# A change to a kernel

A Trainium2 kernel in raw Bass. Each change is traced through the code before it is run; then its result is given, and at the end why.

## The inputs

From the reference program:

~~~python
D_MODEL = 1024
BATCH = 1
SEQ = 1024
DEPTH = 2
CHUNK = 64
N_META = 16
Q_BLOCK = 128
HEAD_DIM = 64
DIFF_WIDTH = D_MODEL // 2
FOX_WIDTH = D_MODEL - DIFF_WIDTH
DIFF_HEADS = DIFF_WIDTH // (2 * HEAD_DIM)
FOX_HEADS = FOX_WIDTH // HEAD_DIM
ROT_DIM = HEAD_DIM // 4
ROPE_THETA = 500000.0
RMS_EPS = 1e-6
SUBLN_EPS = 1e-5
COL_SIZES = (DIFF_WIDTH, DIFF_WIDTH, DIFF_WIDTH, DIFF_WIDTH,
             FOX_WIDTH, FOX_WIDTH, FOX_WIDTH, FOX_HEADS, FOX_WIDTH)
D_IN = 4 * DIFF_WIDTH + 4 * FOX_WIDTH + FOX_HEADS
DEPTH_2 = 1
CTX_LEN = 256
GRID_W = 64
RET_W = D_MODEL // 2
RET_HEADS = 4
RET_HEAD_DIM = RET_W // RET_HEADS
FOURIER_W = D_MODEL - RET_W
FOURIER_GROUPS = 4
FOURIER_GROUP_DIM = FOURIER_W // FOURIER_GROUPS
MIX_W = RET_W + FOURIER_W
IN_W = 4 * RET_W + FOURIER_W
D_FF = ((8 * D_MODEL // 3 + 127) // 128) * 128
CONV_WIDTH = 3
CHUNK_2 = 128
ROPE_BASE = 10000.0
NORM_EPS = 1e-6
N_MOD = 6
_drawn_inputs = setup_inputs
def setup_inputs(seed=0):
    out = dict(first_inputs(seed))
    for name, value in second_inputs(seed + 1).items():
        if name != "x":
            out[name + "_2"] = value
    return out
def setup_inputs(seed=0):
    import zlib
    import numpy as np
    out = dict(_drawn_inputs(seed))
    spreads = {}
    factors = {'forget_bias': 3.333, 'subln_gain': 5.236, 'conv_b_2': 5.707}
    for name, (base, spread) in spreads.items():
        noise = np.random.default_rng([zlib.crc32(name.encode()), seed]).standard_normal(out[name].shape)
        drawn = base * np.exp(spread * noise) if base else spread * noise
        out[name] = __import__('jax').numpy.asarray(drawn.astype(out[name].dtype))
    for name, factor in factors.items():
        out[name] = (out[name] * factor).astype(out[name].dtype)
    return out
~~~

## The kernel

This version passes the check below. Parts that the changes do not touch are left out, as marked.

~~~python
from contextlib import ExitStack
import numpy as np
import concourse.bass as bass
from concourse import mybir
F32 = mybir.dt.float32
F32R = mybir.dt.float32r
ALU = mybir.AluOpType
ACT = mybir.ActivationFunctionType
AX = mybir.AxisListType
SEQ = 1024
NM = 16
L = SEQ + NM
# ... lines 13 to 16 left out
LAM_INIT = [0.8 - 0.6 * float(np.exp(-0.3 * l)) for l in range(2)]
# ... lines 18 to 46 left out
    def take(self, key, freed_by, among, but=None):
        return self.hold(key, freed_by, min((b for b in among if b != but), key=lambda b: self.taken[b]))
    def hold(self, key, freed_by, b):
        before, self.freed[b] = self.freed[b], freed_by
# ... lines 51 to 62 left out
def build(nc, A, S, O):
    ctx = ExitStack()
    with ctx:
# ... lines 66 to 76 left out
        AH = sb("AH", [128, KT, L], F32R)
        AL = sb("AL", [128, KT, L], F32R)
# ... lines 79 to 83 left out
        SM = sb("SM", [128, 64])[:, :]
        COLS = sb("COLS", [128, 96])[:, :]
        with ExitStack() as first_block:
# ... lines 87 to 96 left out
            GT, OTt, TMP, FIN = (own(n, [128, L])[:, :] for n in ("GT", "OTt", "TMP", "FIN"))
# ... lines 98 to 104 left out
        HT = top[:, 0:8192].rearrange("p (a b) -> p a b", a=8)
# ... lines 106 to 109 left out
        HM = OTt[:, 0:1024]
        JK = TMP[:, 0:1024]
# ... lines 112 to 114 left out
        RSTD = SM[:, 8:26]
# ... lines 116 to 120 left out
        hs, os_, xs, ada, adap = S["hs"], S["os"], S["xs"], S["ada"], S["adap"]
# ... lines 122 to 152 left out
        LAT = [[Vf[:, 0:1024], Vf[:, 1024:2048]], [TMP[:, 0:1024], FIN[:, 0:1024]]]
# ... lines 154 to 189 left out
        PLAN, WI = [], {}
        def weight(key, src, split=True):
            WI[key] = len(PLAN)
            PLAN.append((src, split))
        def ada_weight(i):
            c, kk = i // 2, i % 2
            weight(("ada", i), A["w_ada_2"][0][512 * kk:512 * kk + 512, 256 * c:256 * c + 256].rearrange("(k p) n -> p k n", p=128), False)
# ... lines 197 to 237 left out
        SPLITS = [w for w, (_, split) in enumerate(PLAN) if split]
        TURN = {w: i for i, w in enumerate(SPLITS)}
        NEXT = {w: n for w, n in zip(SPLITS, SPLITS[1:])}
        def slot32(w):
            return w % 2
        def split_slot(w):
            return TURN[w] % 2
        BLOCKS = [[(6, 7), (4, 5), (2, 3), (0, 1), (8,)], [(6, 7), (4, 5), (2, 3), (0, 1)]]
        def width(j):
            return NM if j == 8 else NM + 128 * (j + 1)
        def region(j, m):
            if j == 7:
                return 1520 * m
            return 1536 * m + (240 if j == 3 else 0)
        def region_banks(j, m):
            a = region(j, m)
            return range(a // 512, (a + width(j) - 1) // 512 + 1)
        def parts(l, g, bi):
            blk = BLOCKS[l][bi]
            tiles = [8] if blk == (8,) else [8] + list(range(blk[1] + 1))
            return [tiles[0:1]] + [tiles[i:i + 2] for i in range(1, len(tiles), 2)]
        def maps(g):
            return range(2) if g >= 4 else range(1)
        TMP_FREED, P_SLOT, P_FREED, ST_SLOT, ST_FREED, PT_SLOT, PT_FREED, PT_SIDE, T2_SLOT = ({} for _ in range(9))
        def projections(l, g, kind):
            steps = [("split", NEXT[WI[l, g, kind]])]
            for ci in range(3):
                steps += chunk(g, kind, ci)
                if ci == 0 and (l, g, kind) in ADA_OF:
                    steps.append(("late", 1, ("ada", ADA_OF[l, g, kind])))
            if kind == "v":
                steps += [("late", 2 + 2 * quad, ("turn_v", g, quad)) for quad in range(3)]
            if kind == "f":
                steps += [("late", 2 + 5 * i, ("forget", i)) for i in range(4)]
            return steps
        def chunk(g, kind, ci):
            steps = [("unit", g, kind, ci, k) for k in range(KT)]
            if kind in "qk" and g < 4:
# ... lines 276 to 283 stand in the diff
            groups = [[] for _ in range(8)]
            now = [-1]
            def put(share, *step):
                if step[0] == "scores" and step[2] == 7:
                    now[0] += 1
                groups[now[0]].append((step, share))
            def w(j):
                return width(j) / 1040.0
            def js(g, bi):
                return [(g, j) for j in reversed(blocks[bi])]
            for gj in js(0, 0):
                put(6, "scores", *gj)
                put(3, "exp", *gj)
                put(3, "norm", *gj)
            for i, (g, bi) in enumerate(seq):
                new = js(*seq[i + 1]) if i + 1 < len(seq) else []
                if new:
                    put(1 + 2 * w(new[0][1]), "scores", *new[0])
                turns = [(m, n) for m in maps(g) for n in range(len(parts(l, g, bi)))]
                first_exp = 1 if g < 4 else len(parts(l, g, bi)) - 1
                for k, (m, n) in enumerate(turns):
                    put(3 if k == len(turns) - 1 else 1.5, "tr", g, bi, m, n)
                    if k == min(first_exp, len(turns) - 1) and new:
                        put(1, "exp", *new[0])
                if len(new) > 1:
                    put(1 + 3 * w(new[1][1]), "scores", *new[1])
                put(2, "av", g, bi)
                if new:
                    put(1, "norm", *new[0])
                if len(new) > 1:
                    put(2 * w(new[1][1]), "exp", *new[1])
                if bi == len(blocks) - 1:
                    if g < 4:
# ... lines 317 to 322 left out
        def attention_order(l):
            windows = [first_projections(l)] + [[st for g, kind in window for st in projections(l, g, kind)] for window in SLICES[1:]]
# ... lines 325 to 333 left out
            def unit(w):
                while w:
# ... lines 336 to 340 left out
                    if st[0] == "unit":
# ... lines 342 to 348 left out
            while unit(windows[0]):
                pass
            for g in range(8):
                w = windows[g + 1]
                total = sum(s for _, s in groups[g]) * (0.8 if g == 7 else 1.0)
                n_units = sum(1 for st in w if st[0] == "unit")
                given, shares, reloaded = 0, 0.0, 0
                for step, share in groups[g]:
                    if step[0] == "scores" and step[1] < 4 and ("rope_end", step[1], "k", 2) not in done:
                        flush(("rope_end", step[1], "k", 2))
                    if step[0] == "av" and ("turn_v", step[1], 2) not in done:
                        while w and w[0][0] == "unit" and w[0][2] == "v":
                            given += unit(w)
                        flush(("turn_v", step[1], 2))
                    if step == ("gate", 7):
                        while unit(w):
# ... lines 365 to 367 left out
                    while given < min(n_units, n_units * shares / total):
                        given += unit(w)
                    if g == 7 and not w and step[0] in ("tr", "av", "norm") and reloaded < 7:
                        steps.append(("reload", reloaded))
                        reloaded += 1
                while unit(w):
# ... lines 374 to 378 left out
        for l in range(2):
# ... lines 380 to 383 left out
            for st in STEPS[l]:
# ... lines 385 to 390 left out
                elif st[0] == "exp":
# ... lines 392 to 397 left out
                elif st[0] == "tr":
# ... lines 399 to 413 left out
                elif st[0] == "unit" and st[4] == 7:
# ... lines 415 to 418 left out
                elif st[0] == "rope":
# ... lines 420 to 429 left out
        squared, root, logged, rstd = count("squared"), count("root"), count("logged"), count("rstd")
        scaled, fill_tr, fill_hi, fill_lo, fill_tb = count("scaled"), count("fill_tr"), count("fill_hi"), count("fill_lo"), count("fill_tb")
        lat_hi = count("lat_hi")
        gemm_mm, proj_out = count("gemm_mm"), count("proj_out")
        ff, ff_exp = count("ff"), count("ff_exp")
        rope_mm, rope_sin, rope_cos, roped, qk_hi, qk_lo = (count("rope_mm"), count("rope_sin"), count("rope_cos"), count("roped"),
                                                            count("qk_hi"), count("qk_lo"))
# ... lines 437 to 476 left out
        def tr(e, out, in_):
# ... lines 478 to 481 left out
        def tensor_fill(e, tag, tiles, freed_by):
            for gi in range(0, len(tiles), 4):
                for k in range(KT):
# ... lines 485 to 488 left out
                    for i, x in enumerate(tiles[gi:gi + 4]):
# ... lines 490 to 492 left out
                        m = tr(e, bank(b)[:, o:o + r], x[:, 128 * k:128 * k + 128])
                        o += r
                    m.then_inc(*fill_tr.mark((tag, gi, k)))
        def tensor_norm_fill(e, l, p, among=range(8)):
            tiles = LAT[p % 2] if l == "lat" else [FFN_TILES[t] for t in PAIRS[p]] if l == "ffn" else [SCALED[l][t] for t in PAIRS[p]]
            for t in PAIRS[p]:
                e.wait_ge(*scaled.at((l, t)))
            for k in range(KT):
# ... lines 501 to 503 left out
                for i, x in enumerate(tiles):
                    r = x.shape[0]
                    m = tr(e, bank(b)[:, 128 * i:128 * i + r], x[:, 128 * k:128 * k + 128])
# ... lines 507 to 520 left out
        def tensor_attention(e, l):
# ... lines 522 to 527 left out
            def step_unit(g, kind, ci, k):
# ... lines 529 to 549 left out
            def step_fill(p):
                tensor_norm_fill(e, l, p)
            def step_ada(i):
                w = WI["ada", i]
                s = slot32(w)
                b = turn_bank(("ada", i), (ada_copied, i))
# ... lines 556 to 561 left out
            def step_rope(g, kind, ci):
# ... lines 563 to 566 left out
                b = turn_bank(("rope",) + key, (rope_sin, key))
                e.wait_ge(*proj_out.at(key))
                mm(e, bank(b)[:, 0:n], rotm, TMP[:, c:c + n], True, True).then_inc(*rope_mm.mark(key))
            def step_turn_v(g, quad):
# ... lines 571 to 573 left out
                for i, t in enumerate(range(4 * quad, min(4 * quad + 4, 9))):
                    cc, n = (NM + 128 * t, 128) if t < 8 else (0, NM)
                    m = tr(e, bank(b)[0:n, 128 * i:128 * i + 128], TMP[:, cc:cc + n])
# ... lines 577 to 629 left out
            def step_tr(g, bi, m, n):
# ... lines 631 to 638 left out
                for i, t in enumerate(part):
                    for jj, j in enumerate(blk):
# ... lines 641 to 644 left out
                        x = tr(e, bank(b)[0:kr, 256 * i + 128 * jj:256 * i + 128 * jj + rows], P[0:rows, P_SLOT[l, g, j, m], ka:ka + kr])
# ... lines 646 to 666 left out
            def step_fin2(g):
                for ci, (c, n) in enumerate(FIN_CH[l]):
                    b = turn_bank(("fin", l, g, ci), (fin_ms, (l, g, ci)))
                    e.wait_ge(*fin_sq.at((l, g)))
                    mm(e, bank(b)[:, 0:n], ones, FIN[:, c:c + n], True, True).then_inc(*fin_mm.mark((l, g, ci)))
            do = {"unit": step_unit, "fill": step_fill, "ada": step_ada, "rope": step_rope, "turn_v": step_turn_v, "scores": step_scores, "tr": step_tr,
                  "av": step_av, "fin2": step_fin2}
            for st in STEPS[l]:
                if st[0] in do:
                    do[st[0]](*st[1:])
# ... lines 677 to 750 left out
        def tensor_mixer(e):
# ... lines 752 to 756 left out
            def turn(h, what, half, after, src):
# ... lines 758 to 761 left out
                for i in range(4):
                    m = tr(e, bank(b)[:, 128 * i:128 * i + 128], src(i))
# ... lines 764 to 935 left out
        N_TILES = [HT[:, t, :] for t in range(8)] + [HM[0:NM, :]]
        FIN_CH = [CH, [(NM, 352), (NM + 352, 336), (NM + 688, 336)]]
        OUT_COLS = [[NM + 128 * t for t in range(8)] + [0], [NM + 128 * t for t in range(8)]]
        PAIRS = [(0, 1), (2, 3), (4, 5), (6, 7), (8,)]
        PAIR_ORDER = [4, 0, 1, 2, 3]
        PAIR_AT = [(2 * 128 * p + NM, 256) for p in range(4)] + [(0, NM)]
        SCALED = [N_TILES, [Vf[:, 0:1024], Vf[:, 1024:2048], GT[:, 0:1024], FIN[:, 0:1024]] * 2 + [N_TILES[8]]]
# ... lines 943 to 958 left out
        def scalar(e):
            done = [0]
            def split_to(w):
                while done[0] < len(SPLITS) and SPLITS[done[0]] <= w:
                    v = SPLITS[done[0]]
                    s, t = slot32(v), split_slot(v)
                    if done[0] >= 2:
                        c, k = W_OVER.get(SPLITS[done[0] - 2], (w_lo, v))
                        e.wait_ge(*c.at(k))
                    e.wait_ge(*w_in[s].at(v))
                    e.activation(WH[:, t, :], W32[:, s, :], ACT.Copy).then_inc(*w_hi.mark(v))
                    done[0] += 1
            def statistics(tag, tiles, ready, cols, junk):
                r = 128
                for i, x in enumerate(tiles):
                    r = x.shape[0]
                    for c, k in ready(i):
                        e.wait_ge(*c.at(k))
                    if squared.n:
                        e.wait_ge(squared.sem, squared.n)
                    e.activation(junk[0:r, :], x, ACT.Square, accum_out=cols[0:r, i:i + 1]).then_inc(*squared.mark((tag, i)))
                e.wait_ge(*squared.at((tag, len(tiles) - 1)))
                e.activation(cols[0:r, :], cols[0:r, :], ACT.Sqrt, scale=1.0 / D, bias=EPS[0:r, :]).then_inc(*root.mark(tag))
            def fill(tag, tiles, gain, bias=None, tb=None):
                at_, n = 0, 0
                for gi in range(0, len(tiles), 4):
                    tot = sum(rows for rows, _ in tiles[gi:gi + 4])
                    c = tiles[gi][1]
                    for k in range(KT):
                        b = banks.place.get((tag, gi, k), 0)
                        e.wait_ge(*fill_tr.at((tag, gi, k)))
                        if bias is None:
                            e.activation(AH[:, k, c:c + tot], bank(b)[:, 0:tot], ACT.Copy, scale=gain(k)).then_inc(*fill_hi.mark((tag, gi, k)))
                        else:
                            if n >= 2:
                                e.wait_ge(*fill_lo.at((tag, gi, k - 2) if k >= 2 else (tag, gi - 4, k + 6)))
                            e.activation(tb[:, n % 2, 0:tot], bank(b)[:, 0:tot], ACT.Identity, scale=gain(k), bias=bias(k)).then_inc(
                                *fill_tb.mark((tag, gi, k)))
                            n += 1
            def norm_stats(l, p):
                def ready(i):
                    t = PAIRS[p][i]
                    return [(x_in[p], PAIRS[p][-1])] if l == 0 else [(out_added, (("out", 0), 3, t // 2))]
                t0, n = PAIRS[p][0], len(PAIRS[p])
                statistics((l, p), [N_TILES[t] for t in PAIRS[p]], ready, RSTD[:, t0:t0 + n], JK)
            def norm_fill(l, p):
                c, n = PAIR_AT[p]
                for k in range(KT):
                    b = banks.place.get((l, p, k), 0)
# ... lines 1008 to 1013 stand in the diff
                        split_to(WI[l, 0, "k"])
                    if 1 <= i < 4:
                        norm_fill(l, PAIR_ORDER[i - 1])
            def attention(l):
                def qk_free(g, kind):
                    if g >= 2:
                        for m in range(2):
                            e.wait_ge(*score_mm[m].at((l, g - 2, BLOCKS[l][-1][0])))
                def step_split(w):
                    split_to(w)
                def step_fill(p):
                    norm_fill(l, p)
                def step_set_up():
                    e.wait_ge(*const_in[1].at("all"))
                    e.activation(eyer[:, :, :].rearrange("p a b -> p (a b)"), MASKF[:, 0:256], ACT.Copy)
                    e.activation(maskr[:, :, :].rearrange("p a b -> p (a b)"), MASKF[:, 256:640], ACT.Copy)
                    e.activation(selr[:, :, :].rearrange("p a b -> p (a b)"), SELF, ACT.Copy).then_inc(*const_split.mark(0))
                    e.wait_ge(*cs_in.at(0))
                    e.activation(CT, CS, ACT.Exp, scale=-1.0).then_inc(*lam_a.mark("cs"))
                    for i in range(2):
                        e.wait_ge(*lam_v.at((i, 1)))
                        e.activation(SM[:, 4:6], SM[:, 2:4], ACT.Exp).then_inc(*lam_a.mark(i))
                def step_forget(i):
                    if i == 0:
                        e.wait_ge(*ff.at((l, 1)))
                        e.activation(AF, AF, ACT.Exp, scale=-1.0).then_inc(*ff_exp.mark((l, 0)))
                    elif i == 1:
                        e.wait_ge(*ff.at((l, 4)))
                        e.activation(UF, UF, ACT.Ln).then_inc(*ff_exp.mark((l, 1)))
                    elif i == 2:
                        e.wait_ge(*ff.at((l, "sum")))
                        e.activation(C2[0:8, :], AF, ACT.Copy)
                        e.activation(C2[64:72, :], AF, ACT.Copy).then_inc(*ff_exp.mark((l, 2)))
                def step_unit(g, kind, ci, k):
# ... lines 1048 to 1074 left out
                def step_rope_end(g, kind, ci):
# ... lines 1076 to 1081 left out
                def step_exp(g, j):
# ... lines 1083 to 1090 left out
                            e.wait_ge(*NAMED[what].at(k))
                        e.activation(P[0:rows, P_SLOT[u], 0:W], PSf[0:rows, o:o + W], ACT.Exp, bias=st[:, 0:1], accum_out=st[:, 1:2]).then_inc(
                            *exped.mark(u))
                def step_tr(g, bi, m, n):
                    key = (l, g, bi, m, n)
                    if PT_SIDE[key] != "act":
                        return
                    b = banks.place.get(("pt",) + key, 0)
                    e.wait_ge(*pt_mm.at(key))
                    if PT_FREED[l, g, bi, m]:
                        what, k = PT_FREED[l, g, bi, m]
                        e.wait_ge(*NAMED[what].at(k))
                    o, i = pt_evac(l, g, bi, parts(l, g, bi)[n], PT_SLOT[l, g, bi, m], b)
                    e.activation(o, i, ACT.Copy).then_inc(*pt_act.mark(key))
                def step_fin1(g):
                    a = FIN_CH[l][0][0]
                    if g:
                        e.wait_ge(*fin.at((l, g - 1)))
                    e.wait_ge(*av_out.at((l, g, len(BLOCKS[l]) - 1)))
                    e.activation(FIN[:, a:L], OTt[:, a:L], ACT.Square).then_inc(*fin_sq.mark((l, g)))
                def step_fin2(g):
                    a = FIN_CH[l][0][0]
                    e.wait_ge(*fin_ms.at((l, g, 2)))
                    e.activation(FIN[:, a:L], FIN[:, a:L], ACT.Ln).then_inc(*fin_log.mark((l, g, 0)))
                    e.wait_ge(*fin_log.at((l, g, 0)))
                    e.activation(FIN[:, a:L], FIN[:, a:L], ACT.Exp, scale=-0.5).then_inc(*fin_log.mark((l, g, 1)))
                def step_reload(g):
                    c, n = (0, L) if l == 0 else (NM, SEQ)
                    if g == 0:
                        e.wait_ge(*gemm_mm.at((l, 7, "g", 2)))
                    if g < 7:
                        e.wait_ge(*o_in[g % 2].at((l, g)))
                    else:
# ... lines 1124 to 1130 stand in the diff
                        do[st[0]](*st[1:])
            def out_splits(name):
                for q in range(4):
                    if name == ("out", 1) and q == 1:
                        ctx_stats()
                        gates()
                    if name == ("out", 1) and q == 2:
                        e.wait_ge(*mod.at(2))
                        fill("ctx", [(128, 0), (128, 128)], lambda k: G1[:, 1, k:k + 1], lambda k: B1[:, 1, k:k + 1], TBc)
                    for kk in range(2):
                        split_to(WI[name, q, kk] + ((q, kk) < (3, 1)))
                    if name == ("out", 1) and q == 2:
                        decays()
            def ctx_stats():
                e.wait_ge(*o_lo.at((1, 7)))
                statistics("ctx", XC, lambda t: [(xc_in[t], 0)], RSTD[:, 16:18], JK2)
            def gates():
                e.wait_ge(*lg_v.at(1))
                e.activation(K2[:, 8:16], K2[:, 8:16], ACT.Exp, scale=-1.0).then_inc(*lam_a.mark(("lg", 0)))
                e.wait_ge(*lg_v.at(4))
                e.activation(K2[:, 16:24], K2[:, 16:24], ACT.Ln).then_inc(*lam_a.mark(("lg", 1)))
            def decays():
                e.wait_ge(*dec_in.at(0))
                e.wait_ge(*lg_v.at("end"))
                for dr in range(2):
                    for h in range(4):
                        lg = LG[:, 4 * dr + h:4 * dr + h + 1]
                        e.activation(ZE[:, 4 * dr + h, :], DEC[:, 4 * dr:4 * dr + 4], ACT.Exp, scale=lg).then_inc(*dec_exp.mark(("ze", dr, h)))
                        e.activation(XI[:, h, dr, :], DEC[:, 8 + 128 * dr:136 + 128 * dr], ACT.Exp, scale=lg).then_inc(*dec_exp.mark(("xi", dr, h)))
                for h in range(4):
                    if h:
                        e.wait_ge(*dm_v.at(h - 1))
                    e.activation(E1, DEC[:, 264:392], ACT.Exp, scale=LG[:, h:h + 1]).then_inc(*dm_exp.mark((h, 0)))
                    e.activation(E2, DEC[:, 392:520], ACT.Exp, scale=LG[:, 4 + h:5 + h]).then_inc(*dm_exp.mark((h, 1)))
            def final_stats(p):
                statistics(("fin", p), [HT[:, t, :] for t in PAIRS[p]], lambda i: [(out_added, (("out", 1), 3, p))], RSTD[:, 2 * p:2 * p + 2], JK2)
            def lat_stats(p):
                statistics(("lat", p), [HT[:, t, :] for t in PAIRS[p]], lambda i: [(fg_mul, PAIRS[p][i])], RSTD[:, 8 + 2 * p:10 + 2 * p], JK2)
# ... lines 1169 to 1176 left out
            def between_blocks():
# ... lines 1178 to 1181 left out
                for q in range(4):
                    split_to(WI["ctx", q, 1])
# ... lines 1184 to 1186 left out
                    split_to(WI["ctx", q, 1] + 1)
# ... lines 1188 to 1191 left out
            def mixer():
                turns = [None, None]
                def project(h, kind, ci):
                    c, n = CH2[ci]
                    if (ci == 0 and (h or kind not in "qk")) or (ci == 1 and h == 0 and kind == "k"):
                        split_to(WI["mix", h, kind] + 1)
# ... lines 1198 to 1209 left out
                split_to(WI["mix", 0, "k"])
# ... lines 1211 to 1215 left out
                for h in range(4):
# ... lines 1217 to 1221 left out
                    else:
                        split_to(WI["fou", 0] + 1)
# ... lines 1224 to 1242 left out
            def fourier():
# ... lines 1244 to 1250 left out
                for g in range(4):
                    split_to(WI["fou", g] + 1)
# ... lines 1253 to 1261 left out
                    if g == 3:
                        split_to(WI["dft", 1])
# ... lines 1264 to 1271 left out
                split_to(WI["out2", 0, 0])
                for i in range(5):
# ... lines 1274 to 1276 left out
                    if i == 3:
                        split_to(WI["out2", 0, 1])
# ... lines 1279 to 1281 left out
                for q in range(4):
                    for kk in range(2):
                        split_to(WI["out2", q, kk] + ((q, kk) < (3, 1)))
                    for p in range(4 if q < 3 else 0):
                        mix_squares(q, p)
                def mix_root(p):
                    e.wait_ge(*mix_v.at(("sum", p)))
                    r = RSTD[:, 2 * p:2 * p + 2]
                    e.activation(r, r, ACT.Sqrt, scale=1.0 / D, bias=EPS).then_inc(*root.mark(("mix", p)))
                def sum_stats(p):
                    statistics(("mix2", p), [MX[:, t, :] for t in PAIRS[p]], lambda i: [(mix_v, ("add", PAIRS[p][i]))], RSTD[:, 8 + 2 * p:10 + 2 * p], JF)
# ... lines 1293 to 1302 left out
                split_to(WI["up", 0, 0])
                ffn_fill(1)
                split_to(WI["up", 0, 1])
# ... lines 1306 to 1328 left out
            def ffn():
                e.wait_ge(*cw_in.at(0))
                for j in range(FT):
                    for ab, ci in UP_ORDER[j]:
                        if ci == 0 if j else (ab, ci) == (1, 1):
                            split_to(WI["up", j, ab] + 1)
# ... lines 1335 to 1351 left out
                for half in range(2):
                    for k in range(FT):
                        if k % 2 == 0:
                            split_to(WI["down", half, k] + 1)
# ... lines 1356 to 1365 left out
                        if half and 1 <= k <= 8:
# ... lines 1367 to 1370 left out
                            e.activation(Jf[:, 0:512], F_OUT[t], ACT.Square, accum_out=RSTD[:, t:t + 1]).then_inc(*end_sq.mark((t, 0)))
# ... lines 1372 to 1376 left out
                for t in range(8):
# ... lines 1378 to 1380 left out
                    e.activation(Jf[:, 512:1024], bank(banks.place.get(("down", 1, t), 0)), ACT.Square, accum_out=RSTD[:, 8 + t:9 + t]).then_inc(
                        *end_sq.mark((t, 1)))
                    e.wait_ge(*end_v.at(("sum", t)))
                    r = RSTD[:, t:t + 1]
# ... lines 1385 to 1405 left out
        def vector(e):
            done = [0]
            def split_to(w):
                while done[0] < len(SPLITS) and SPLITS[done[0]] <= w:
                    v = SPLITS[done[0]]
                    s, t = slot32(v), split_slot(v)
                    e.wait_ge(*w_hi.at(v))
                    e.tensor_tensor(WL[:, t, :], W32[:, s, :], f(WH[:, t, :]), ALU.subtract).then_inc(*w_lo.mark(v))
                    done[0] += 1
# ... lines 1415 to 1417 left out
            def fill(tag, tiles, gain, tb=None, xh=AH, xl=AL):
                n = 0
                for gi in range(0, len(tiles), 4):
                    tot = sum(rows for rows, _ in tiles[gi:gi + 4])
                    c = tiles[gi][1]
                    for k in range(KT):
                        b = banks.place.get((tag, gi, k), 0)
                        hi, lo = xh[:, k, c:c + tot], xl[:, k, c:c + tot]
                        if tb is None:
                            e.wait_ge(*fill_hi.at((tag, gi, k)))
                            e.scalar_tensor_tensor(lo, bank(b)[:, 0:tot], gain(k), f(hi), ALU.mult, ALU.subtract).then_inc(*fill_lo.mark((tag, gi, k)))
                        else:
                            tv = tb[:, n % 2, 0:tot]
                            e.wait_ge(*fill_tb.at((tag, gi, k)))
                            e.tensor_copy(hi, tv).then_inc(*fill_hi.mark((tag, gi, k)))
                            e.wait_ge(*fill_hi.at((tag, gi, k)))
                            e.tensor_tensor(lo, tv, f(hi), ALU.subtract).then_inc(*fill_lo.mark((tag, gi, k)))
                            n += 1
            def norm_scale(l, p):
                t0, n = PAIRS[p][0], len(PAIRS[p])
                r = NM if t0 == 8 else 128
                inverse((l, p), RSTD[:, t0:t0 + n], r)
                e.wait_ge(*rstd.at((l, p)))
                if l and p in (2, 3):
                    e.wait_ge(*fill_tr.at((l, p - 2, 7)))
                for t in PAIRS[p]:
                    e.tensor_scalar(SCALED[l][t], N_TILES[t], RSTD[0:r, t:t + 1], None, ALU.mult).then_inc(*scaled.mark((l, t)))
            def norm_fill(l, p):
                c, n = PAIR_AT[p]
                for k in range(KT):
                    b = banks.place.get((l, p, k), 0)
                    hi, lo = AH[:, k, c:c + n], AL[:, k, c:c + n]
                    e.wait_ge(*fill_hi.at((l, p, k)))
# ... lines 1451 to 1460 stand in the diff
                        split_to(WI[l, 0, "k"])
                    if 1 <= i < 4:
                        norm_fill(l, PAIR_ORDER[i - 1])
            def attention(l):
                def step_split(w):
                    split_to(w)
                def step_fill(p):
                    norm_fill(l, p)
                def step_ada(i):
                    b = banks.place.get(("ada", i), 0)
                    e.wait_ge(*ada_mm.at(WI["ada", i]))
                    if i >= 2:
                        e.wait_ge(*ada_out[i % 2].at(i - 2))
                    e.tensor_copy(AST[:, i % 2, :], bank(b)[:, 0:256]).then_inc(*ada_copied.mark(i))
                def step_set_up():
                    e.wait_ge(*lam_in.at(0))
                    for i in range(2):
                        if i:
                            e.wait_ge(*lam_v.at((0, 3)))
                        e.tensor_tensor(LAMP, LAMT[:, i, 0:4:2, :], LAMT[:, i, 1:4:2, :], ALU.mult).then_inc(*lam_v.mark((i, 0)))
                        e.wait_ge(*lam_v.at((i, 0)))
                        e.tensor_reduce(SM[:, 2:4], LAMP, AX.X, ALU.add).then_inc(*lam_v.mark((i, 1)))
                        e.wait_ge(*lam_a.at(i))
                        e.tensor_tensor(SM[:, 6:7], SM[:, 5:6], SM[:, 4:5], ALU.subtract).then_inc(*lam_v.mark((i, 2)))
                        e.wait_ge(*lam_v.at((i, 2)))
                        e.tensor_scalar(LB[:, i:i + 1], SM[:, 6:7], -LAM_INIT[i], None, ALU.add).then_inc(*lam_v.mark((i, 3)))
                    e.wait_ge(*lam_a.at("cs"))
                    e.tensor_scalar(CT, CT, 1.0, None, ALU.add).then_inc(*lam_v.mark(("cs", 1)))
                    e.wait_ge(*lam_v.at(("cs", 1)))
                    e.reciprocal(CT, CT).then_inc(*lam_v.mark(("cs", 2)))
                    e.wait_ge(*lam_v.at(("cs", 2)))
                    e.tensor_tensor(CS, CS, CT, ALU.mult).then_inc(*lam_v.mark(("cs", 3)))
                def step_forget(i):
# ... lines 1494 to 1519 left out
                def step_unit(g, kind, ci, k):
# ... lines 1521 to 1533 left out
                def step_rope(g, kind, ci):
                    c, n = CH[ci]
                    key = (l, g, kind, ci)
                    b = banks.place.get(("rope",) + key, 0)
                    e.wait_ge(*rope_mm.at(key))
                    e.tensor_tensor(T2[:, T2_SLOT[key], 0:n], bank(b)[:, 0:n], sinT[:, c:c + n], ALU.mult).then_inc(*rope_sin.mark(key))
                def step_rope_add(g, kind, ci):
# ... lines 1541 to 1545 left out
                def step_rope_end(g, kind, ci):
# ... lines 1547 to 1591 left out
                def step_tr(g, bi, m, n):
# ... lines 1593 to 1605 left out
                        e.tensor_copy(PT[:, pt, part[0], :], bank(b)[:, 0:256])
                        e.tensor_copy(PT[:, pt, part[1], 128:256], bank(b)[:, 384:512]).then_inc(*pt_dve.mark(key))
                def step_av(g, bi):
                    blk = BLOCKS[l][bi]
                    meta = blk == (8,)
                    nq = NM if meta else 256
                    q0 = 0 if meta else NM + 128 * blk[0]
                    b = banks.place.get(("av", l, g, bi), 0)
                    e.wait_ge(*av_mm.at((l, g, bi)))
                    if bi == 0:
                        if g:
                            e.wait_ge(*o_stored.at((l, g - 1)))
                        elif l:
                            e.wait_ge(*fill_tr.at((1, 4, 7)))
                    e.tensor_copy(OTt[:, q0:q0 + nq], bank(b)[:, 0:nq]).then_inc(*av_out.mark((l, g, bi)))
                def step_fin2(g):
                    for ci, (c, n) in enumerate(FIN_CH[l]):
                        b = banks.place.get(("fin", l, g, ci), 0)
                        e.wait_ge(*fin_mm.at((l, g, ci)))
                        e.tensor_scalar(FIN[:, c:c + n], bank(b)[:, 0:n], 1.0 / 128, 1e-5, ALU.mult, ALU.add).then_inc(*fin_ms.mark((l, g, ci)))
                    a, b = FIN_CH[l][0][0], L
                    e.wait_ge(*fin_log.at((l, g, 1)))
                    e.scalar_tensor_tensor(OTt[:, a:b], OTt[:, a:b], COLS[:, 16 + l:17 + l], FIN[:, a:b], ALU.mult, ALU.mult).then_inc(*fin.mark((l, g)))
                def step_gate(g):
                    sc = 0.5 * (1.0 - LAM_INIT[l]) if g < 4 else 0.5
                    c, n = (0, L) if l == 0 else (NM, SEQ)
                    if g < 4:
                        e.wait_ge(*fin.at((l, g)))
                    else:
                        e.wait_ge(*av_out.at((l, g, len(BLOCKS[l]) - 1)))
                    e.scalar_tensor_tensor(OTt[:, c:c + n], OTt[:, c:c + n], sc, GT[:, c:c + n], ALU.mult, ALU.mult).then_inc(*gated.mark((l, g)))
                def step_reload(g):
                    c, n = (0, L) if l == 0 else (NM, SEQ)
# ... lines 1639 to 1645 stand in the diff
                    if st[0] in do:
                        do[st[0]](*st[1:])
            def out(l):
                name = ("out", l)
                def add(q, p):
                    c = slice(256 * q, 256 * q + 256)
                    b = banks.place.get((name, q, p), 0)
                    e.wait_ge(*out_mm.at((name, q, p)))
                    if p < 4:
                        if q == 0:
                            for t in (2 * p, 2 * p + 1):
                                e.wait_ge(*tile_in[t].at(1 + l))
                        o = HT[:, 2 * p:2 * p + 2, c]
                        e.tensor_tensor(o, o, bank(b).rearrange("p (a b) -> p a b", a=2), ALU.add).then_inc(*out_added.mark((name, q, p)))
                    else:
                        if q == 0:
                            e.wait_ge(*tile_in[8].at(1))
                        e.tensor_tensor(HM[0:NM, c], HM[0:NM, c], bank(b)[0:NM, 0:256], ALU.add).then_inc(*out_added.mark((name, q, p)))
                for q in range(4):
                    if l == 1 and q == 1:
                        inverse("ctx", RSTD[:, 16:18])
                        e.wait_ge(*rstd.at("ctx"))
                        for t in range(2):
                            e.tensor_scalar(XC[t], XC[t], RSTD[:, 16 + t:17 + t], None, ALU.mult).then_inc(*scaled.mark(("ctx", t)))
                        modulation()
                    if l == 1 and q == 2:
                        fill("ctx", [(128, 0), (128, 128)], None, TBc, CAH, CAL)
                    for kk in range(2):
                        split_to(WI[name, q, kk] + ((q, kk) < (3, 1)))
                    if q < 3:
                        for p in range(len(OUT_COLS[l]) // 2 + len(OUT_COLS[l]) % 2):
                            add(q, p)
# ... lines 1678 to 1683 left out
            def final_scale(p):
                inverse(("fin", p), RSTD[:, 2 * p:2 * p + 2])
# ... lines 1686 to 1688 left out
                for t in PAIRS[p]:
                    x = HT[:, t, :]
                    e.scalar_tensor_tensor(x, x, RSTD[:, t:t + 1], FG, ALU.mult, ALU.mult).then_inc(*fg_mul.mark(t))
            def lat_scale(p):
                inverse(("lat", p), RSTD[:, 8 + 2 * p:10 + 2 * p])
# ... lines 1694 to 1696 left out
                for i, t in enumerate(PAIRS[p]):
                    e.tensor_scalar(LAT[p % 2][i], HT[:, t, :], RSTD[:, 8 + t:9 + t], None, ALU.mult).then_inc(*scaled.mark(("lat", t)))
# ... lines 1699 to 1703 left out
            def between_blocks(add):
# ... lines 1705 to 1711 left out
                for q in range(4):
                    split_to(WI["ctx", q, 1])
# ... lines 1714 to 1716 left out
                    split_to(WI["ctx", q, 1] + 1)
# ... lines 1718 to 1766 left out
            def mixer():
                def project(h, kind, ci):
                    c, n = CH2[ci]
                    if (ci == 0 and (h or kind not in "qk")) or (ci == 1 and h == 0 and kind == "k"):
                        split_to(WI["mix", h, kind] + 1)
# ... lines 1772 to 1798 left out
                split_to(WI["mix", 0, "k"])
# ... lines 1800 to 1806 left out
                for h in range(4):
# ... lines 1808 to 1846 left out
                    else:
                        split_to(WI["fou", 0] + 1)
# ... lines 1849 to 1874 left out
            def fourier():
# ... lines 1876 to 1887 left out
                for g in range(4):
                    split_to(WI["fou", g] + 1)
# ... lines 1890 to 1896 left out
                split_to(WI["dft", 1])
# ... lines 1898 to 1901 left out
                split_to(WI["out2", 0, 0])
                for i in range(5):
# ... lines 1904 to 1910 left out
                    if i == 3:
                        split_to(WI["out2", 0, 1])
                    if i:
                        lo(3 + i, FTt[:, i - 1, :])
                for q in range(4):
                    for kk in range(2):
                        split_to(WI["out2", q, kk] + ((q, kk) < (3, 1)))
                    for p in range(4 if q < 3 else 0):
                        mix_evict(q, p)
                def mix_sum(p):
                    mix_evict(3, p)
                    e.tensor_reduce(RSTD[:, 2 * p:2 * p + 2], SQ[:, 2 * p:2 * p + 2, :], AX.X, ALU.add).then_inc(*mix_v.mark(("sum", p)))
                def mix_add(p):
                    inverse(("mix", p), RSTD[:, 2 * p:2 * p + 2])
                    e.wait_ge(*rstd.at(("mix", p)))
                    e.wait_ge(*mix_dve.at((3, p)))
                    for t in PAIRS[p]:
                        x = MX[:, t, :]
                        e.wait_ge(*tile_in[t].at("xl"))
                        e.scalar_tensor_tensor(x, x, RSTD[:, t:t + 1], XL[:, t % 4, :], ALU.mult, ALU.add).then_inc(*mix_v.mark(("add", t)))
                def mix_scale(p):
                    inverse(("mix2", p), RSTD[:, 8 + 2 * p:10 + 2 * p])
                    e.wait_ge(*rstd.at(("mix2", p)))
                    for t in PAIRS[p]:
                        e.tensor_scalar(FFN_TILES[t], MX[:, t, :], RSTD[:, 8 + t:9 + t], None, ALU.mult).then_inc(*scaled.mark(("ffn", t)))
# ... lines 1936 to 1945 left out
                split_to(WI["up", 0, 0])
                ffn_fill(1)
                split_to(WI["up", 0, 1])
# ... lines 1949 to 1966 left out
            def ffn():
                e.wait_ge(*cw_in.at(0))
                for j in range(FT):
                    for ab, ci in UP_ORDER[j]:
                        if ci == 0 if j else (ab, ci) == (1, 1):
                            split_to(WI["up", j, ab] + 1)
# ... lines 1973 to 1996 left out
                for half in range(2):
                    for k in range(FT):
                        if k % 2 == 0:
                            split_to(WI["down", half, k] + 1)
# ... lines 2001 to 2017 left out
                for t in range(8):
                    r = RSTD[:, t:t + 1]
                    e.wait_ge(*end_sq.at((t, 1)))
                    e.tensor_tensor(r, r, RSTD[:, 8 + t:9 + t], ALU.add).then_inc(*end_v.mark(("sum", t)))
# ... lines 2022 to 2027 left out
                    e.scalar_tensor_tensor(XLf[:, t, :], G[:, t, :], r, XLf[:, t, :], ALU.mult, ALU.add).then_inc(*end_v.mark(("add", t)))
# ... lines 2029 to 2038 left out
        def gpsimd(e):
            def attention(l):
                c, n = (0, L) if l == 0 else (NM, SEQ)
                for st in STEPS[l]:
                    if st[0] == "ada":
# ... lines 2044 to 2046 left out
                    elif st[0] == "rope":
# ... lines 2048 to 2062 left out
                    elif st[0] == "reload" and st[1] < 7:
# ... lines 2064 to 2071 left out
                        e.dma_start((FIN if g % 2 else TMP)[:, c:c + n], os_[g][:, c:c + n]).then_inc(*o_in[g % 2].landed((l, g)))
# ... lines 2073 to 2081 left out
            def gate_rows(dst, tmp, i):
                e.dma_start(dst, ada[0:1, 1024 * i:1024 * i + 1024].broadcast_to([128, 1024])).then_inc(*ga_in.landed((i, "row")))
# ... lines 2084 to 2109 left out
            e.dma_start(ada, GR[0:2, :, :].rearrange("p a b -> p (a b)")).then_inc(*gates_out.landed(0))
# ... lines 2111 to 2137 left out
            def residual(p):
                for t in PAIRS[p]:
# ... lines 2140 to 2300 left out
SCRATCH = {"hs": (L, D), "os": (8, 128, L), "xs": (SEQ, D), "ada": (2, 2 * D), "adap": (2, 128, 6 * D)}
def kernel(**inputs):
# ... lines 2303 to 2308 left out
    S = {n: nc.dram_tensor(f"s_{n}", s, F32, kind="Internal").ap() for n, s in SCRATCH.items()}
# ... lines 2310 to 2313 left out
~~~

## The check

Each version is built for the chip and then run in the instruction-level simulator with its race detector on. The run must end, and the outputs must be finite and agree with the reference within bounds. A version can fail by a data race, a semaphore race, a deadlock, NaN or inf, wrong values, a read of memory that it has not written, or a refusal by the build. The simulator fills memory that was never written with NaN and refuses most reads of bytes that still belong to an earlier tile. The race detector takes semaphore waits and drains, with what follows from them, as order. Queue order serves between TensorE's matmuls and transposes, except in the row-tile case below; on another engine it does not order a compute instruction's write after an earlier compute instruction's read, whatever the distance. It also counts as data races, when nothing orders them, two engines on one PSUM bank and 32-partition quadrant, reads included; two matmuls from different row tiles of one tiling mode into one bank and quadrant; and two Pool instructions in which different Q7 cores both read or both write the same 16 partitions, the cores being counted from each operand's start partition. A wait on an engine's compute instruction covers its earlier compute instructions. Most reads of SBUF or PSUM bytes last written under another tensor's name are refused, padding included.

## Change 1, to the kernel above

~~~diff
--- before.py
+++ after.py
@@ -276,8 +276,11 @@
                 steps += [("late", n, (what, g, kind, ci)) for n, what in ((2, "rope"), (4, "rope_add"), (7 if g == 0 else 9, "rope_end"))]
             return steps
         def first_projections(l):
+            if l == 0:
+                return (chunk(0, "q", 0) + [("fill", 2), ("stats", 3)] + chunk(0, "k", 0) + chunk(0, "q", 1) + [("fill", 3)] + chunk(0, "k", 1)
+                        + [("set_up",)] + chunk(0, "q", 2) + [("split", NEXT[WI[l, 0, "k"]])] + chunk(0, "k", 2) + projections(l, 0, "f") + projections(l, 0, "v"))
             return (chunk(0, "q", 0) + [("fill", 2)] + chunk(0, "k", 0) + [("fill", 3)] + chunk(0, "q", 1) + chunk(0, "q", 2)
-                    + [("split", NEXT[WI[l, 0, "k"]])] + chunk(0, "k", 1) + [("set_up",)] * (l == 0) + chunk(0, "k", 2) + projections(l, 0, "f") + projections(l, 0, "v"))
+                    + [("split", NEXT[WI[l, 0, "k"]])] + chunk(0, "k", 1) + chunk(0, "k", 2) + projections(l, 0, "f") + projections(l, 0, "v"))
         def attention_steps(l):
             blocks = BLOCKS[l]
             seq = [(g, bi) for g in range(8) for bi in range(len(blocks))]
@@ -1008,6 +1011,17 @@
                     e.wait_ge(*fill_tr.at((l, p, k)))
                     e.activation(AH[:, k, c:c + n], bank(b)[:, 0:n], ACT.Copy, scale=COLS[:, 8 * l + k:8 * l + k + 1]).then_inc(*fill_hi.mark((l, p, k)))
             def norm(l):
+                if l == 0:
+                    norm_stats(0, 4)
+                    norm_stats(0, 0)
+                    norm_fill(0, 4)
+                    norm_stats(0, 1)
+                    norm_fill(0, 0)
+                    split_to(WI[0, 0, "q"])
+                    norm_fill(0, 1)
+                    norm_stats(0, 2)
+                    split_to(WI[0, 0, "k"])
+                    return
                 for i, p in enumerate(PAIR_ORDER):
                     norm_stats(l, p)
                     if i == 3:
@@ -1124,7 +1138,9 @@
                         e.wait_ge(*gated.at((l, 7)))
                     src = OTt if g == 7 else FIN if g % 2 else TMP
                     e.activation(AH[:, g, c:c + n], src[:, c:c + n], ACT.Copy).then_inc(*o_hi.mark((l, g)))
-                do = {"split": step_split, "unit": step_unit, "fill": step_fill, "set_up": step_set_up, "forget": step_forget, "rope_end": step_rope_end, "exp": step_exp, "tr": step_tr,
+                def step_stats(p):
+                    norm_stats(l, p)
+                do = {"split": step_split, "unit": step_unit, "fill": step_fill, "stats": step_stats, "set_up": step_set_up, "forget": step_forget, "rope_end": step_rope_end, "exp": step_exp, "tr": step_tr,
                       "fin1": step_fin1, "fin2": step_fin2, "reload": step_reload}
                 for st in STEPS[l]:
                     if st[0] in do:
@@ -1451,10 +1467,20 @@
                     e.scalar_tensor_tensor(lo, bank(b)[:, 0:n], COLS[:, 8 * l + k:8 * l + k + 1], f(hi), ALU.mult, ALU.subtract).then_inc(
                         *fill_lo.mark((l, p, k)))
             def norm(l, add=None):
-                if add:
-                    add(0)
+                if l == 0:
+                    norm_scale(0, 4)
+                    norm_scale(0, 0)
+                    norm_fill(0, 4)
+                    norm_scale(0, 1)
+                    norm_fill(0, 0)
+                    split_to(WI[0, 0, "q"])
+                    norm_fill(0, 1)
+                    norm_scale(0, 2)
+                    split_to(WI[0, 0, "k"])
+                    return
+                add(0)
                 for i, p in enumerate(PAIR_ORDER):
-                    if add and i < 4:
+                    if i < 4:
                         add(i + 1)
                     norm_scale(l, p)
                     if i == 3:
@@ -1639,7 +1665,9 @@
                     src = OTt if g == 7 else FIN if g % 2 else TMP
                     e.wait_ge(*o_hi.at((l, g)))
                     e.tensor_tensor(AL[:, g, c:c + n], src[:, c:c + n], f(AH[:, g, c:c + n]), ALU.subtract).then_inc(*o_lo.mark((l, g)))
-                do = {"split": step_split, "unit": step_unit, "fill": step_fill, "set_up": step_set_up, "ada": step_ada, "forget": step_forget, "rope": step_rope, "rope_add": step_rope_add, "rope_end": step_rope_end,
+                def step_stats(p):
+                    norm_scale(l, p)
+                do = {"split": step_split, "unit": step_unit, "fill": step_fill, "stats": step_stats, "set_up": step_set_up, "ada": step_ada, "forget": step_forget, "rope": step_rope, "rope_add": step_rope_add, "rope_end": step_rope_end,
                       "turn_v": step_turn_v, "scores": step_scores, "norm": step_norm, "tr": step_tr, "av": step_av, "fin2": step_fin2,
                       "gate": step_gate, "reload": step_reload}
                 for st in STEPS[l]:
~~~

### Trace

1. The diff, hunk by hunk.
- Hunk 1, `first_projections(0)`: new order q0, fill 2, `("stats", 3)`, k0, q1, fill 3, k1, set_up, q2, split, k2. Layer 1 keeps its list. It touches the `rope`, `rope_add` and `rope_end` delays, `TMP`, and the banks of fill 3.
- Hunk 2, scalar `norm(0)`: pairs 4, 0, 1, 2 only. It touches `JK`, `RSTD`, `AH`, `WH`, `squared`, `root`, `fill_hi`, `w_hi`.
- Hunk 3, scalar `step_stats`: runs `norm_stats(l, p)` inside `attention`.
- Hunk 4, vector `norm(0)`: mirrors hunk 2 with `norm_scale`. The `add` guards are dropped for layer 1.
- Hunk 5, vector `step_stats`: runs `norm_scale(l, p)` inside `attention`.

2. The moved statistics of pair 3. `statistics` writes `junk[0:r, :]`, and `norm_stats` passes `JK = TMP[:, 0:1024]`. Pair 3 is tiles (6, 7), so two Squares each write `TMP[0:128, 0:1024]`. Their waits are `x_in[3]` and `squared.n`, the previous Square. In the passing order, pair 3 is `i == 4` of `PAIR_ORDER`, so these writes stand on ScalarE before every attention step. They now stand after `chunk(0, "q", 0)` and `("fill", 2)`.

3. Who uses `TMP` in attention? The TensorE `step_rope` has `e.wait_ge(*proj_out.at(key))`, then `mm(..., rotm, TMP[:, c:c + n], ...)`. So the projection of q, chunk 0, is put into `TMP[:, c:c + n]` by the instruction that marks `proj_out`. That happens in `step_unit` at the eighth unit, whose lines are left out. By `FIN_CH = [CH, [(16, 352), (368, 336), (704, 336)]]`, chunk 0 of `CH` starts at or near column 0 and is about 350 wide, inside `JK`'s columns 0 to 1023.

4. Where does `rope` fall in the step list? `chunk` appends `("late", 2, ("rope", ...))` after its eight units, with 4 for `rope_add` and 7 for `rope_end`. The code of `unit` is partly left out. The numbers read as counts of later units, and the next units are those of `chunk(0, "k", 0)`. The list is then: q0 units 0 to 7, fill 2, stats 3, k0 units 0 and 1, rope q0, two units, rope_add q0. The Squares of pair 3 therefore come between the write of q0 into `TMP` and the reads of it.

5. Is the pair ordered if ScalarE writes q0 into `TMP`? The sequence on ScalarE is the q0 write marking `proj_out`, eight activations of `norm_fill(0, 2)`, then the Square. The Square waits on `squared.n`, an earlier instruction than the q0 write. The fill activations wait on `fill_tr`, which TensorE raises after waiting on `scaled` and on bank releases.
- A bank release can carry a chain. `tensor_norm_fill` takes eight banks among `range(8)`, least recently taken first, so the eighth transpose may reuse the bank of unit q0 and wait on its release. ScalarE's wait on `fill_tr (0, 2, 7)` would then order the q0 write before the Square.
- The choice of bank and the release counter are in left-out lines, so this write-after-write may or may not be ordered.

6. The same pair if VectorE writes q0 into `TMP`. The Square has no direct wait on it, and only the bank chain of step 5 could order it. The question stays open in the same way.

7. The read. TensorE's rope matmul reads `TMP[:, c:c + n]` after waiting on `proj_out` of q0 and on the release of its bank from `turn_bank`.
- `proj_out` precedes the Squares, so it does not cover them.
- Earlier TensorE waits are fill 2's waits on `scaled` and on bank releases, and the waits of k0 units 0 and 1: `w_lo` of the k weight and a bank release.
- The last ScalarE instructions that these can reach are `fill_hi (0, 2, k)` and the `w_hi` of `split_to(WI[0, 0, "k"])`, all issued before the Squares.
- The first ScalarE work after stats 3 that TensorE could wait on belongs to the eighth unit of k0 or to `rope_end` q0, and both come later in the list than rope q0.
- TensorE waits on `scaled (0, 6)` and `(0, 7)` only at fill 3, after `chunk(0, "q", 1)`.
- In the other direction, the Squares carry no wait on `rope_mm`.

So the ScalarE write of `TMP[:, 0:1024]` and the TensorE read of `TMP[:, c:c + n]` are ordered by nothing in either direction. This is a data race, whichever way steps 5 and 6 resolve.

8. The values. If the Squares land first, rope reads squares of `x` in place of q. These are finite, so the result would be wrong values, but the detector flags the unordered pair at the access, before any comparison.

9. Can the new order deadlock first?
- ScalarE: stats 4 and stats 0 need DMA and `EPS`, which VectorE sets ahead of its `norm(0)`. `norm_fill(0, 4)` needs `fill_tr (0, 4, k)`, which needs `scaled (0, 8)`, the first vector step.
- VectorE: `norm_scale(0, 0)` needs `root (0, 0)`, issued before ScalarE's first fill. `norm_fill(0, 4)` follows `fill_hi`. `norm_scale(0, 1)` follows stats 1, and `norm_fill(0, 0)` follows that on both engines.
- The q split: VectorE waits on `w_hi`, and both engines place it between fill 0 and fill 1. The k split closes both lists.
- TensorE's fills of pairs 4, 0 and 1 need only `scaled` and bank releases from earlier fills, all reachable.
- At stats 3, `norm_scale(0, 3)` waits on `root (0, 3)`, which needs `x_in[3]` only. Fill 3 on TensorE comes later and finds `scaled` raised.

No cycle forms up to the race.

10. Is `AH` filled before q1 reads it? `PAIR_AT` gives pair 2 columns 528 to 783 and pair 3 columns 784 to 1039. A chunk 1 ending near column 704 lies within pairs 1 and 2, so q1 before fill 3 is sound. q2 and k2 come after fill 3. The exact `CH` is left out.

11. Remaining places. `RSTD[:, 6:8]` is `SM[:, 14:16]`, apart from `SM[:, 2:7]` of set_up. The Sqrt is followed by `inverse` through `root`. `norm_scale(0, 3)` scales `N_TILES[6]` and `N_TILES[7]` in place, after `root` covers the Squares' reads. For layer 1, `add` is passed and the calls `add(0)` to `add(4)` are the same. No new operand, buffer or bank count appears, so the build has no new ground for refusal.

12. Weighing. The printed lines give one fault. The junk output of stats 3 now lands in `TMP` while q0 lives there, and the rope matmul's read has no order against it. It holds on every schedule, given that the `late` delay counts units. Wrong values follow from the same pair but would be met later. The forecast is a data race on `TMP` between the Square of pair 3 and the handling of q0.

Verdict before the run: it fails with a data race (chance of passing: 6 in 100).

### Result

The version failed with a data race.

~~~text
RaceCondition: Single-core race (core 0)
READ(TMP) without proper synchronization with prior op WRITE(TMP) which is Activation instruction #47, but this READ is only synchronized with Activation instructions through #45.
Prior Instruction I-19613 : ACT Activation wait:S[squared]>=7 out=[dt.float32@TMP_set:[[1040, 128], [1, 1024]], dt.float32@SM_set+14:[[64, 128], [1, 1]]] in=[dt.float32@top_set+6144:[[8768, 128], [1, 1024]], 0, 1, 0] func=ActivationFunctionType.Square  update:S[squared]++1
Current Instruction I-178 :  PE Matmult wait:S[proj_out]>=1 out=[dt.float32@PS_set+3584:[[4096, 128], [1, 352]]] in=[dt.float32@TMP_set:[[1040, 128], [1, 352]], dt.float32@rotm_set:[[128, 128], [1, 128]]] start_tensor_calc=True stop_tensor_calc=True tile_size=(128, 128) tile_position=(0, 0)  update:S[rope_mm]++1
~~~

## Trying a fix

Step 7 of the trace found this fault. Instruction #47, waiting for `squared` >= 7, is the Square of tile 6, with input offset 6144 and output 1024 columns of `TMP`. I-178 is the q0 rope matmul reading `TMP` columns 0 to 351; its wait and known order reach only #45.

~~~diff
--- before.py
+++ after.py
@@ -278,5 +278,5 @@
         def first_projections(l):
             if l == 0:
-                return (chunk(0, "q", 0) + [("fill", 2), ("stats", 3)] + chunk(0, "k", 0) + chunk(0, "q", 1) + [("fill", 3)] + chunk(0, "k", 1)
+                return ([("stats", 3)] + chunk(0, "q", 0) + [("fill", 2)] + chunk(0, "k", 0) + chunk(0, "q", 1) + [("fill", 3)] + chunk(0, "k", 1)
                         + [("set_up",)] + chunk(0, "q", 2) + [("split", NEXT[WI[l, 0, "k"]])] + chunk(0, "k", 2) + projections(l, 0, "f") + projections(l, 0, "v"))
             return (chunk(0, "q", 0) + [("fill", 2)] + chunk(0, "k", 0) + [("fill", 3)] + chunk(0, "q", 1) + chunk(0, "q", 2)
~~~

Both Squares now precede the q0 write into `TMP`. ScalarE's Sqrt waits for them through `squared`, and VectorE's `norm_scale` waits through `root`, so a q0 write on either engine is ordered and `proj_out` carries that order to rope. Statistics still follow the k split inside attention. The risks are the left-out step merger, which now meets a step before the first unit, and a second fault around the moved `set_up` or fill 3. Both look small. Chance of passing: 88 in 100.

The patched version passed the check.

The pass confirms that statistics placed ahead of q0 close the race, and that the step list accepts a step before its first unit, whose merger is left out. It was not run on a chip. The patch cures the fault. It gives up a part of the change: on ScalarE and VectorE, pair 3's statistics again precede the q0 handling and fill 2. That is where the passing version had them, after the k split as well. The earlier q split, pair 2's statistics after fill 1, and the new places of fill 3, the later split and `set_up` stay. For a q0 write on VectorE the argument rests on the wait on `root` in `inverse`, whose lines are left out.

## Why change 1 failed

The deciding rule is the check's: between engines only semaphore waits, drains and what follows from them give order. A wait on an engine's compute instruction covers its earlier compute instructions, not its later ones. Before the change, the Squares of pair 3 stood in `norm`, ahead of ScalarE's attention steps, so later waits on ScalarE covered them.

A chip is exposed too. The Trainium skill, "Trainium Architecture — The Big Picture", says engines run independently and unsynchronised access to shared memory is a real hazard. A Square landing after the q write would replace q by squares (not run).

The trace in hindsight. Step 7 decided it, and it holds: `proj_out` of q0 does not cover the Squares, and they carry no wait on `rope_mm`. The message confirms the first column of the statistics in step 11, column 14 of `SM`, and the chunk start and width guessed in step 3. With the Square as the prior access, it agrees with step 4's guess, resting on left-out lines of `unit`, that rope q0 follows stats 3. Step 3's claim that the instruction marking `proj_out` writes `TMP` rested on left-out lines. The doubts of steps 5 and 6, the q0 write against the Square, were not the reported race; which engine writes q0 stays unprinted. Step 10 rested on the unprinted `CH`. The pass of the patched version bears out step 9, for a slightly different order: the rest of the new sequence does not deadlock.

To carry over. When a step is moved from a prologue into an interleaved step list in raw Bass, resolve its throwaway output (here `JK`, a view of `TMP`) to the underlying tensor, and check that semaphore waits or drains, directly or through a chain, order it against each engine that writes or reads that tensor at the new position.
